# A change to a kernel

A Trainium2 kernel in raw Bass. Each change is traced through the code before it is run; then its result is given, and at the end why.

## The inputs

From the reference program:

~~~python
D_MODEL = 1024
BATCH = 1
SEQ = 512
DEPTH = 1
MIX_WIDTH = D_MODEL
SSM_WIDTH = MIX_WIDTH // 2
ATTN_WIDTH = MIX_WIDTH - SSM_WIDTH
SSM_GROUP = 16
SSM_GROUPS = SSM_WIDTH // SSM_GROUP
SSM_STATE = 64
HEAD_DIM = 64
N_HEADS = ATTN_WIDTH // HEAD_DIM
IDX_HEADS = 8
IDX_DIM = 64
TOPK_MAX = 256
QBLOCK = 32
NUM_BUCKETS = 32
MAX_DISTANCE = 128
EPS = 1e-6
DT_MIN = 1e-3
DT_MAX = 1e-1
SPLITS = (SSM_WIDTH, SSM_WIDTH, ATTN_WIDTH, ATTN_WIDTH, ATTN_WIDTH, ATTN_WIDTH,
          IDX_HEADS * IDX_DIM, IDX_DIM, IDX_HEADS)
IN_WIDTH = 2 * SSM_WIDTH + 4 * ATTN_WIDTH + IDX_HEADS * IDX_DIM + IDX_DIM + IDX_HEADS
POOL_WINDOWS = (2, 4, 8, 16)
N_POOL_GROUPS = len(POOL_WINDOWS)
POOL_GROUP = D_MODEL // 8
POOL_WIDTH = POOL_GROUP * N_POOL_GROUPS
N_HEADS_2 = D_MODEL // HEAD_DIM
N_KV_GROUPS = 2
HEADS_PER_GROUP = N_HEADS_2 // N_KV_GROUPS
ATTN_WIDTH_2 = N_HEADS_2 * HEAD_DIM
N_NSA_BRANCHES = 3
KV_WIDTH = N_NSA_BRANCHES * 2 * N_KV_GROUPS * HEAD_DIM
CMP_BLOCK = 32
def setup_inputs(seed=0):
    out = dict(first_inputs(seed))
    for name, value in second_inputs(seed + 1).items():
        if name != "x":
            out[name + "_2"] = value
    return out
def setup_inputs(seed=0):
    import zlib
    import numpy as np
    out = dict(_drawn_inputs(seed))
    spreads = {}
    factors = {'rel_bias': 4.714,
     'norm_g': 7.694,
     'b_ada': 8.0,
     'q_gain': 8.0,
     'k_gain': 8.0,
     'a_re': 64.0,
     'a_im': 64.0,
     'log_dt': 64.0,
     'b_re': 64.0,
     'b_im': 64.0,
     'c_re': 64.0,
     'c_im': 64.0,
     'w_glu': 3.007,
     'b_glu': 64.0,
     'q_norm_w_2': 38.002,
     'k_norm_w_2': 42.723,
     'cmp_b1_2': 64.0,
     'conv_b_2': 33.856,
     'attn_norm_w_2': 4.286,
     'pool_scale_2': 8.0,
     'cmp_pos_2': 5.92,
     'cmp_w1_2': 3.41,
     'ffn_norm_w_2': 8.0}
    for name, (base, spread) in spreads.items():
        noise = np.random.default_rng([zlib.crc32(name.encode()), seed]).standard_normal(out[name].shape)
        drawn = base * np.exp(spread * noise) if base else spread * noise
        out[name] = __import__('jax').numpy.asarray(drawn.astype(out[name].dtype))
    for name, factor in factors.items():
        out[name] = (out[name] * factor).astype(out[name].dtype)
    return out
~~~

## The kernel

This version passes the check below. Parts that the changes do not touch are left out, as marked.

~~~python
import math
from contextlib import ExitStack
import numpy as np
import concourse.bass as bass
from concourse import mybir
S = 512
D = 1024
KT = D // 128
TT = S // 128
NEG = -1.0e30
TAKEN = -3.0e38
EPS = 1e-6
# ... lines 13 to 20 left out
DFF = 2752
FT = -(-DFF // 128)
SQ2PI = math.sqrt(2.0 / math.pi)
def program(nc, x, c, rel_bias, norm_g, w_ada, b_ada, w_in, q_gain, k_gain, a_re, a_im, log_dt,
# ... lines 25 to 34 left out
    with ctx:
        def sem(name):
            return ctx.enter_context(nc.semaphore(name))
        ARENA = 53200
        arena = ctx.enter_context(nc.sbuf_tensor("arena", [128, ARENA], f32))
        bank = [ctx.enter_context(nc.psum_tensor(f"bank{i}", [128, 512], f32)) for i in range(8)]
        class Zone:
            def __init__(self, at, end=ARENA):
                self.at, self.end = at, end
            def take(self, words, *shape):
                a = arena[:, self.at:self.at + words]
                self.at += words
                assert self.at <= self.end, (self.at, self.end)
                if len(shape) > 1:
                    names = "abcd"[:len(shape)]
                    a = a.rearrange(f"p ({' '.join(names)}) -> p {' '.join(names)}",
                                    **{n: s for n, s in zip(names, shape)})
                return a
# ... lines 53 to 55 left out
        xrow = z.take(4096, TT, D)
# ... lines 57 to 151 left out
        OB0 = z.at
        oT2 = z.take(4096, 8, S)
        mg = z.take(4096, TT, D)
        cvw = z.take(2 * 88, 2, 4, FT)
        cvr = z.take(2 * 128, 2, 128)
        pTc = z.take(2048, TT, 512)
        w3 = arena[:, OB0 - 5120:OB0 - 1024].rearrange("p (k n) -> p k n", k=KT)
        xn2 = arena[:, OB0:OB0 + 4096].rearrange("p (a b) -> p a b", a=TT)
        kcT = arena[:, OB0 - 4096:OB0 - 4096 + 3072].rearrange("p (a g n) -> p a g n", a=2, g=3)
        kvr = arena[:, OB0:OB0 + 2048].rearrange("p (a b) -> p a b", a=TT)
        kdup = arena[:, OB0 + 2048:OB0 + 4096].rearrange("p (a b) -> p a b", a=TT)
        q2b = arena[:, OB0 + 4096:OB0 + 6144].rearrange("p (a b) -> p a b", a=TT)
        kcd = arena[:, OB0 + 6144:OB0 + 8192].rearrange("p (a b) -> p a b", a=TT)
        mT = hT
        z = Zone(BASE)
        aT = z.take(FT * 512, FT, S)
        fc = z.take(4 * 512, 2, 2, 512)
        ft = z.take(2 * 512, 2, 512)
        upS = z.take(2 * 2 * 512, 2, 2, 512)
# ... lines 171 to 177 stand in the diff
        uses = [0] * 8
        def name_proj(*names):
            for n in names:
                b = len(PROJ) % 4
                PROJ[n], PBANK[n], PUSE[n] = len(PROJ), b, uses[b]
                uses[b] += 1
        def name_aux(*names, banks=None):
            for n in names:
                b = 4 + len(AUX) % 4 if banks is None else banks
                AUX[n], ABANK[n], AUSE[n] = len(AUX), b, uses[b]
                uses[b] += 1
        def name_fill(*names, banks=7):
            for n in names:
                FILL[n], FBANK[n], FUSE[n] = len(FILL), banks, uses[banks]
                uses[banks] += 1
        def four(name):
            return [(name, t) for t in range(TT)]
# ... lines 195 to 198 left out
        name_aux("ccol", "lam", "cols", *[("x", k) for k in range(KT)], "c1", "c2", "bt0", "bt1",
                 "rb", "rb2", ("mod", 0), ("mod", 1), ("mod", 2), ("mod", 3), "cols2")
        name_proj(*four("u"), "ki", *four("qi"), *four("k"), *four("v"), *four("q"), *four("z"), *four("az"))
# ... lines 202 to 254 left out
        name_proj(*four("ya0"), *four("ya1"))
# ... lines 256 to 259 left out
        UP_ORDER = [FT - 2, FT - 1] + list(range(FT - 2))
        UP_AT = {j: n for n, j in enumerate(UP_ORDER)}
        NG = FT - 2
# ... lines 263 to 266 left out
        for j in UP_ORDER[:2]:
            for a in range(2):
                TAP[a, j] = len(TAP)
        for J in range(NG // 2 + 1):
            for a in (1, 0):
# ... lines 272 to 279 stand in the diff
            return bank[PBANK[name]]
        def abank(name):
            return bank[ABANK[name]]
        def fbank(name):
            return bank[FBANK[name]]
        def proj_ready(eng, name):
            eng.wait_ge(proj_done, PROJ[name] + 1)
        def aux_ready(eng, name):
            eng.wait_ge(aux_done, AUX[name] + 1)
# ... lines 289 to 302 left out
        def cols_of(w, k0, k1, c0, c1):
            return w[0, k0 * 128:k1 * 128, c0:c1].rearrange("(k p) n -> p k n", p=128)
# ... lines 305 to 307 left out
        def chunk(name, last, kt, n, parts):
            CHUNKS.append((name, last, kt, n, parts))
# ... lines 310 to 319 left out
        for j in range(2):
            chunk(("out", j), ("proj", (f"out{j}", 3)), KT, 512,
                  [(0, 512, lambda j=j: cols_of(w_out, 0, KT, 512 * j, 512 * j + 512))])
        def wchunk(name, last, w, kt, c0, n=512):
            chunk(name, ("proj", last), kt, n, [(0, n, lambda: cols_of(w, 0, kt, c0, c0 + n))])
# ... lines 325 to 328 left out
        chunk("c1", ("aux", ("hid", 1)), 32, 128,
# ... lines 330 to 333 left out
        chunk("yp1", ("fill", ("yp1", 3)), 4, 512, [(0, 512, lambda: cols_of(w_pool_br_2, 0, 4, 512, 1024))])
        for name, c0 in (("m10", OFF_MG + 1024), ("m11", OFF_MG + 1536)):
            chunk(name, ("fill", (name, 3)), KT, 512,
                  [(0, 512, lambda c0=c0: cols_of(w_in_2, 0, KT, c0, c0 + 512))])
# ... lines 338 to 340 left out
        wchunk("wo1", ("wo1", 3), w_o_2, KT, 512)
        for J in (FT // 2 - 1, *range(FT // 2 - 1)):
            n = 256 if J < FT // 2 - 1 else 192
            chunk(("f", J), ("proj", ("fv", FT - 1)) if J == FT // 2 - 1 else ("product", 14 * J + 14), KT, 512,
                  [(0, n, lambda J=J, n=n: cols_of(w_up_2, 0, KT, 256 * J, 256 * J + n)),
# ... lines 346 to 364 stand in the diff
            eng.wait_ge(slot_full[s], full)
            return slot_view(s, kt, n)
        u_dram = nc.dram_tensor("u_dram", (G, GC, L, NCH), f32).ap()
        y_dram = nc.dram_tensor("y_dram", (G, GC, L, NCH), f32).ap()
        rb_one_dram = nc.dram_tensor("rb_one_dram", (8, 640), f32).ap()
# ... lines 370 to 434 left out
        sz_tanh = sem("sz_tanh")
        y_skip = sem("y_skip")
        y_tanh = sem("y_tanh")
        z_done = sem("z_done")
        ys_done = sem("ys_done")
        kv1_in = sem("kv1_in")
        x_again = [sem(f"x_again{a}") for a in range(2)]
        x1_done = sem("x1_done")
        chunk_used = sem("chunk_used")
        small_in = sem("small_in")
        pw_in = sem("pw_in")
        conv_in = sem("conv_in")
        cvw_done = sem("cvw_done")
        kc_zero = sem("kc_zero")
        pooled_done = sem("pooled_done")
        kgain_done = sem("kgain_done")
        krope_done = sem("krope_done")
# ... lines 452 to 468 left out
        x2_done = sem("x2_done")
        tap_done = sem("tap_done")
        hsum_done = sem("hsum_done")
        wsum_done = sem("wsum_done")
# ... lines 473 to 478 stand in the diff
        x3_done = sem("x3_done")
        out_done = sem("out_done")
        class Steps:
            def __init__(self, eng, s):
# ... lines 483 to 500 left out
        def _(sp_):
# ... lines 502 to 511 left out
            for t in range(TT):
                sp_.dma_start(xrow[:, t, :], x[0, 128 * t:128 * t + 128, :]).then_inc(x_in[t], 16)
            ada_load(0)
            ada_load(1)
            for a, src in enumerate((b_re, b_im)):
                for half in range(2):
                    sp_.dma_start(braw[a][0:32, 1024 * half:1024 * half + 1024],
                                  src[0].rearrange("g p i -> g (p i)")).then_inc(b_in, 16)
            for a, src in enumerate((c_re, c_im, c_re)):
                sp_.dma_start(craw[:, :, a, :], src[0].rearrange("(m g) o p -> (g o) m p", g=8)).then_inc(craw_in, 16)
# ... lines 522 to 527 left out
            sp_.dma_start(wki, cols_of(w_in, 0, KT, 3584, 3656)).then_inc(wki_in, 16)
# ... lines 529 to 553 left out
            for n, (name, last, kt, cols, parts) in enumerate(CHUNKS):
# ... lines 555 to 580 left out
                    ssm_swap(3)
                if name == ("gate", 0):
                    ssm_back(3)
                if name == "kv2":
                    aux_ready(sp_, ("pv", NS1 - 1))
                    sp_.dma_start(w3, cols_of(w_in_2, 0, KT, OFF_KV, OFF_KV + 512)).then_inc(kv1_in, 16)
                if n >= 2:
                    kind, res = CHUNKS[n - 2][1]
                    if kind == "used":
                        sp_.wait_ge(chunk_used, res)
                    elif kind == "product":
                        sp_.wait_ge(product_done, res)
                    elif kind == "aux":
                        sp_.wait_ge(aux_done, AUX[res] + 1)
                    elif kind == "fill":
                        fill_ready(sp_, res)
                    else:
                        sp_.wait_ge(proj_done, PROJ[res] + 1)
                w = slot_view(n % 2, kt, cols)
                for c0, c1, src in parts:
# ... lines 601 to 617 stand in the diff
            seen = [0, 0]
            def begin_aux(name):
                assert AUX[name] == seen[0], (name, AUX[name], seen)
                seen[0] += 1
                if AUSE[name]:
                    pe.wait_ge(bank_free[ABANK[name]], AUSE[name])
                return bank[ABANK[name]]
            def begin_proj(name):
# ... lines 626 to 629 left out
                return bank[PBANK[name]]
            def one_rows(name, t, chunk_name, act, n=512):
                w = weights(pe, chunk_name)
                kt = w.shape[1]
                ps = begin_proj((name, t))
# ... lines 635 to 637 left out
                mm.then_inc(proj_done, 1)
            def one_cols(name, j, chunk_name, act):
                w = weights(pe, chunk_name)
# ... lines 641 to 645 left out
                mm.then_inc(proj_done, 1)
# ... lines 647 to 652 left out
            def turn(name, blocks, eye=None):
# ... lines 654 to 659 left out
                mm.then_inc(aux_done, 1)
# ... lines 661 to 672 left out
            def u_step(s):
                pe.wait_ge(wu_in[s], 16)
                w = slot_view(0, KT, 512)
                for k in range(4 * s, 4 * s + 4):
# ... lines 677 to 680 left out
                    for j in range(4):
# ... lines 682 to 684 left out
                        if k == KT - 1:
                            mm.then_inc(proj_done, 1)
            def mod_turn(s):
# ... lines 688 to 692 left out
                mm.then_inc(aux_done, 1)
# ... lines 694 to 697 left out
            for a in range(2):
# ... lines 699 to 701 left out
                mm.then_inc(aux_done, 1)
# ... lines 703 to 705 left out
            for name, c0, n in (("rb", 0, 512), ("rb2", 512, 128)):
                pe.matmul(begin_aux(name)[0:8, 0:n], rb_in[0:33, :], onehot[0:33, c0:c0 + n],
                          start=True, stop=True).then_inc(aux_done, 1)
# ... lines 709 to 717 left out
            def ssm_taps(q):
# ... lines 719 to 721 left out
                for a in range(2):
# ... lines 723 to 727 left out
                    mm.then_inc(aux_done, 1)
# ... lines 729 to 735 left out
            def ssm_chunks(q):
# ... lines 737 to 743 left out
                mm.then_inc(aux_done, 1)
            def ssm_out(q):
# ... lines 746 to 754 left out
                mm.then_inc(aux_done, 1)
            def rels(hp):
                for i in range(1, TT):
                    n = 128 * (i + 1)
                    for h in (2 * hp, 2 * hp + 1):
                        r = 64 * (h % 2)
                        pe.matmul(begin_aux(("rel", i, h))[:, 0:n], qiT[r:r + 64, hp, 128 * i:128 * i + 128],
                                  kiT[r:r + 64, 0:n], start=True, stop=True).then_inc(aux_done, 1)
# ... lines 763 to 766 left out
            mm.then_inc(proj_done, 1)
# ... lines 768 to 830 left out
            def pair_values(n):
# ... lines 832 to 835 left out
                for m in range(i + 1):
                    for e in range(2):
                        mm = pe.matmul(ps[64 * e:64 * e + 64, 0:128], v1[:, m, 128 * p + 64 * e:128 * p + 64 * e + 64],
                                       pT[:, n % 2, e, 128 * m:128 * m + 128], start=(m == 0), stop=(m == i),
                                       skip_group_check=True)
                mm.then_inc(aux_done, 1)
            def pair_fill(n):
                for key, k in FILL1_MM[2 * n:2 * n + 2]:
                    kind, j = key
# ... lines 845 to 852 left out
                    s_, _, kt, cols = CH[key if kind == "gate" else "glu"]
# ... lines 854 to 922 left out
            for a in range(2):
# ... lines 924 to 928 left out
                mm.then_inc(aux_done, 1)
# ... lines 930 to 944 left out
            mm.then_inc(aux_done, 1)
# ... lines 946 to 950 left out
            mm.then_inc(aux_done, 1)
# ... lines 952 to 955 left out
            for j in range(4):
                pe.matmul(begin_proj(("ypm", j))[:, :], pwS[:, j, :], plT[:, j, :], start=True, stop=True)\
                    .then_inc(proj_done, 1)
# ... lines 959 to 969 left out
            for i in range(TT + 1):
                if i < TT:
                    for odd in range(2):
# ... lines 973 to 978 left out
                        mm.then_inc(aux_done, 1)
# ... lines 980 to 998 left out
            def sub_values(n):
# ... lines 1000 to 1002 left out
                if b == 0:
                    pe.wait_ge(bank_free[ABANK[key]], AUSE[key])
                    pe.matmul(ps[:, 0:128], vbd[:, g, 128 * (p % 2):128 * (p % 2) + 128],
                              pTc[:, i, 128 * (p // 2):128 * (p // 2) + 128], start=True, stop=False,
                              skip_group_check=True)
# ... lines 1008 to 1016 left out
                else:
                    assert AUX[key] == seen[0], (key, seen)
                    seen[0] += 1
                    mm.then_inc(aux_done, 1)
            def sub_fill(n):
                for m in range(FILL_TO[n - 1] if n else 0, FILL_TO[n]):
# ... lines 1023 to 1027 left out
                    s_, _, kt, cols = CH[key[0]]
# ... lines 1029 to 1093 left out
            for a, key in enumerate(("fg", "fv")):
                up_part(a, key, FT - 2, slice(384, 512)).then_inc(proj_done, 1)
            for a, key in enumerate(("fg", "fv")):
                begin_proj((key, FT - 1))
                up_part(a, key, FT - 1, slice(0, 512)).then_inc(proj_done, 1)
            def up_group(g):
                J, a = g // 2, g % 2
# ... lines 1101 to 1104 left out
                def product(b, left, right, first):
                    ps = bank[b0 + b][:, 0:256]
                    for k in range(4):
                        mm = pe.matmul(ps, left[:, k, :], right[:, k, :], start=(first and k == 0), stop=(k == 3),
                                       skip_group_check=True)
# ... lines 1110 to 1113 left out
                else:
                    pe.wait_ge(block_done, 4 * (g - 2) + 4)
# ... lines 1116 to 1121 left out
                pe.wait_ge(pcopy_done, 4 * g + 1)
                product(0, wS[:, a, 1], hS[:, 1], False)
                pe.wait_ge(pcopy_done, 4 * g + 2)
                product(1, wS[:, a, 3], B[1][1], False)
                pe.wait_ge(pcopy_done, 4 * g + 3)
# ... lines 1127 to 1150 stand in the diff
            for a, src in ((0, a_re), (1, a_im)):
                for half in range(2):
                    act.dma_start(lraw[0:32, a, 64 * half:64 * half + 64], src[0]).then_inc(lam_in, 16)
            for at, n, src in ROWS:
                act.dma_start(colr[at:at + n, :], src).then_inc(rows_in, 16)
            aux_ready(act, "ccol")
            act.activation(silc[:, 8:16], abank("ccol")[:, 0:8], ACT.Tanh, scale=0.5).then_inc(act_tanhc, 1)
            aux_ready(act, "lam")
            act.activation(sp[:, 2:4, :], abank("lam")[:, 0:64].rearrange("p (a b) -> p a b", a=2), ACT.Copy)\
               .then_inc(afree("lam"), 1)
            for t in range(TT):
# ... lines 1162 to 1164 left out
                act.activation(sqx, xrow[:, t, :], ACT.Square, accum_out=stat[:, t:t + 1]).then_inc(sq_done, 1)
            for t in range(TT):
                act.wait_ge(root_done, t + 1)
                act.activation(xrow[:, t, :], xrow[:, t, :], ACT.Copy, scale=stat[:, t:t + 1]).then_inc(xn_done, 1)
            def h_even(k):
                act.wait_ge(mod_done, k // 4 + 1)
                act.activation(hT[:, k, :], hT[:, k, :], ACT.Identity, scale=modc[:, 8 + k:9 + k],
                               bias=modc[:, k:k + 1]).then_inc(ha_ready, 1)
            for k in range(KT):
                aux_ready(act, ("x", k))
                act.activation(hT[:, k, :], abank(("x", k))[:, :], ACT.Copy).then_inc(afree(("x", k)), 1)
# ... lines 1176 to 1186 left out
            for name, c0, n in (("rb", 0, 512), ("rb2", 512, 128)):
                aux_ready(act, name)
                act.activation(rb_row[0:8, c0:c0 + n], abank(name)[0:8, 0:n], ACT.Copy).then_inc(afree(name), 1)
            h_even(0)
            h_even(2)
            for at, n, src in ROWS2:
                act.dma_start(colr[at:at + n, :], src).then_inc(rows2_in, 16)
            for at, src in GCOLS:
                for half in range(2):
                    act.dma_start(colr[at:at + 1, 64 * half:64 * half + 64], src).then_inc(rows2_in, 16)
# ... lines 1197 to 1203 left out
            def ssm_taps(q):
                for a in range(2):
# ... lines 1206 to 1210 left out
                    act.activation(Kx[0:GC, 4 * a:4 * a + 4, 112:240],
                                   abank(("k", q, a))[0:GC, :].rearrange("p (a b) -> p a b", a=4),
                                   ACT.Copy).then_inc(afree(("k", q, a)), 1)
            def ssm_inputs(q):
                for a in range(2):
                    aux_ready(act, ("z", q, a))
                    act.activation(Wn[:, 4 * a:4 * a + 4, :],
                                   abank(("z", q, a))[:, :].rearrange("p (a b) -> p a b", a=4),
                                   ACT.Copy).then_inc(afree(("z", q, a)), 1)
# ... lines 1220 to 1222 left out
            def ssm_chunks(q):
                aux_ready(act, ("v", q))
                if q:
                    act.wait_ge(aux_done, AUX[("y", q - 1)] + 1)
                act.activation(Vb, abank(("v", q))[:, :].rearrange("p (a b) -> p a b", a=QG),
                               ACT.Copy).then_inc(afree(("v", q)), 1)
            def ssm_out(q):
# ... lines 1230 to 1232 left out
                act.activation(Yq[q], abank(("y", q))[:, :].rearrange("p (a b) -> p a b", a=QG),
                               ACT.Copy).then_inc(afree(("y", q)), 1)
            for j in range(4):
                proj_ready(act, ("u", j))
                act.activation(u[:, j, :].rearrange("p (s c) -> p s c", s=L),
                               pbank(("u", j))[:, :].rearrange("p (c s) -> p s c", s=L),
                               ACT.Copy).then_inc(pfree(("u", j)), 1)
            def qi_in(j):
                proj_ready(act, ("qi", j))
                act.activation(qiT[:, j, :], pbank(("qi", j))[:, :], ACT.Copy).then_inc(pfree(("qi", j)), 1)
# ... lines 1243 to 1245 left out
            act.activation(wiT, pbank("ki")[64:72, :], ACT.Copy).then_inc(pfree("ki"), 1)
# ... lines 1247 to 1256 left out
            def az_in(t):
                proj_ready(act, ("az", t))
                act.activation(az[:, t, :], pbank(("az", t))[:, :], ACT.Tanh, scale=0.5).then_inc(az_tanh, 1)
            def z_in(j):
                proj_ready(act, ("z", j))
                act.activation(sz[:, j, :].rearrange("p (s c) -> p s c", s=L),
                               pbank(("z", j))[:, :].rearrange("p (c s) -> p s c", s=L),
                               ACT.Tanh, scale=0.5).then_inc(sz_tanh, 1)
# ... lines 1265 to 1274 left out
            def gelu_tanh(j):
                act.wait_ge(y_skip, j + 1)
                act.activation(gt[:, j % 2, :], gt[:, j % 2, :], ACT.Tanh, scale=SQ2PI * 0.044715).then_inc(y_tanh, 1)
# ... lines 1278 to 1280 left out
            act.activation(wi, abank("wi")[:, 0:32].rearrange("p (a b) -> p a b", a=TT), ACT.Copy,
                           scale=8 ** -0.5).then_inc(afree("wi"), 1)
# ... lines 1283 to 1332 left out
            def pair_exp(n):
                i, p = SUB1[n]
                for e in range(2):
                    act.wait_ge(lg_done, 2 * n + e + 1)
                    buf = pr[:, n % 3, e, 0:128 * (i + 1)]
                    c0, c1 = 16 + 2 * (n % 2) + e, 40 + 2 * (n % 4) + e
                    act.activation(buf, buf, ACT.Exp, scale=-1.0, bias=sml[:, c0:c0 + 1],
                                   accum_out=sml[:, c1:c1 + 1]).then_inc(exp_done, 1)
            def pair_turned(n):
# ... lines 1342 to 1344 left out
                for e in range(2):
                    aux_ready(act, ("pt", n, e))
                    act.activation(pT[:, n % 2, e, 0:128 * (i + 1)], abank(("pt", n, e))[:, 0:128 * (i + 1)],
                                   ACT.Copy).then_inc(afree(("pt", n, e)), 1)
# ... lines 1349 to 1361 left out
            def many_columns_in(key, dst, ms, src=None):
                for m in ms:
                    aux_ready(act, (key, m))
                    act.activation(dst[:, m, :], abank((key, m))[:, :], ACT.Copy).then_inc(afree((key, m)), 1)
# ... lines 1366 to 1383 left out
            def up_in(j):
                proj_ready(act, ("up", j))
                act.activation(upT[:, j, :], pbank(("up", j))[:, :], ACT.Copy).then_inc(pfree(("up", j)), 1)
# ... lines 1387 to 1412 left out
            act.activation(kcmp[:, :, 0:NCMP], abank("kcm")[:, 0:64].rearrange("p (a b) -> p a b", a=2)[:, :, 0:NCMP],
                           ACT.Copy).then_inc(afree("kcm"), 1)
            tanh_rows("m00", mg, 0, (2, 3))
            for j in range(4):
                proj_ready(act, ("ypm", j))
                act.activation(ypT[:, j, :], pbank(("ypm", j))[:, :], ACT.Copy,
                               scale=colv[:, CV_PS + j:CV_PS + j + 1]).then_inc(pfree(("ypm", j)), 1)
# ... lines 1420 to 1429 left out
            def sub_exp(n):
                i, p, b = SUB2[n]
                for e in range(2):
                    act.wait_ge(lg2_done, 2 * n + e + 1)
                    buf = pr2[:, n % 3, e, 0:128 * (i + 1)]
                    c0, c1 = 16 + 2 * (n % 2) + e, 40 + 2 * (n % 4) + e
                    act.activation(buf, buf, ACT.Exp, scale=-1.0, bias=sml[:, c0:c0 + 1],
                                   accum_out=sml[:, c1:c1 + 1]).then_inc(exp2_done, 1)
            def sub_turned(n):
# ... lines 1439 to 1443 left out
                for e in range(2):
                    aux_ready(act, ("pt2", n, e))
                    act.activation(pT2[:, n % 2, e, 0:128 * (i + 1)], abank(("pt2", n, e))[:, 0:128 * (i + 1)],
                                   ACT.Copy).then_inc(afree(("pt2", n, e)), 1)
            for n in range(NS2 + 2):
# ... lines 1449 to 1452 left out
                if n < NS2:
                    for key, t in fill_ends(n):
                        if key != "yp1":
                            fill_ready(act, (key, t))
                            act.activation({"m10": row2, "m11": plT}[key][:, t, :], fbank((key, t))[:, :], ACT.Tanh,
                                           scale=0.5).then_inc(ffree((key, t)), 1)
# ... lines 1459 to 1464 left out
            def up_bias(a, j, src):
                m = src.shape[0]
                n = UP_AT[j]
                if a == 0 and n >= 2:
                    act.wait_ge(act_done, n - 1)
                act.activation(fc[0:m, n % 2, a, :], src, ACT.Identity,
                               scale=cvw[0:m, a, 2, j:j + 1], bias=cvw[0:m, a, 3, j:j + 1]).then_inc(tap_done, 1)
            def up_tanh(j, m=128):
                n = UP_AT[j]
                act.wait_ge(gatec_done, n + 1)
                act.activation(ft[0:m, n % 2, :], fc[0:m, n % 2, 0, :], ACT.Tanh, scale=0.5).then_inc(ftanh_done, 1)
            def up_copies(g):
                b0 = 4 * (1 - g % 2)
                for c, (b, n) in enumerate(((0, 1), (1, 2), (2, 3), (0, 5))):
                    act.wait_ge(product_done, 7 * g + n)
                    act.activation(upP[:, g % 2, c, :], bank[b0 + b][:, 0:256], ACT.Copy).then_inc(pcopy_done, 1)
            act.wait_ge(cvw_done, 2)
            for j, m in ((FT - 2, 128), (FT - 1, 64)):
                for a, key in enumerate(("fg", "fv")):
# ... lines 1484 to 1486 left out
            for J in range(NG // 2 + 1):
                if J:
                    for h in range(2):
                        act.wait_ge(block_done, 4 * (2 * J - 1) + 2 * h + 2)
                        up_bias(1, 2 * J - 2 + h, upS[:, 1, h, :])
                if J < NG // 2:
                    up_copies(2 * J)
                    for h in range(2):
                        act.wait_ge(block_done, 4 * (2 * J) + 2 * h + 2)
                        up_bias(0, 2 * J + h, upS[:, 0, h, :])
# ... lines 1497 to 1502 stand in the diff
            pool.dma_start(onehot[0:33, :], k_bucket).then_inc(onehot_in, 16)
            pool.dma_start(rb_in[0:32, :], rel_bias).then_inc(rb_in_s, 16)
            pool.memset(rb_in[32:33, :], 1.0).then_inc(rb_one, 1)
            pool.wait_ge(rb_one, 1)
# ... lines 1507 to 1515 left out
            def x_roots():
                for t in range(TT):
                    root(slice(t, t + 1))
# ... lines 1519 to 1522 left out
            def consts_load():
# ... lines 1524 to 1528 left out
                for a, src in enumerate(GAINS):
                    pool.dma_start(gains[:, 128 + 64 * a:192 + 64 * a], src.partition_broadcast(128)).then_inc(gains_in, 16)
            for q in range(NQ):
# ... lines 1532 to 1548 left out
                pool.sem_inc(cl_done, 1)
# ... lines 1550 to 1559 left out
                pool.sem_inc(zt_done, 1)
# ... lines 1561 to 1575 left out
                pool.sem_inc(e_done, 1)
# ... lines 1577 to 1589 left out
                pool.tensor_tensor(Vb, Vb, w2, ALU.subtract).then_inc(s_done, 1)
# ... lines 1591 to 1593 left out
            pool.dma_start(xrow[:, 0:2, :], x_rows[:, 0:2, :]).then_inc(x_again[0], 16)
# ... lines 1595 to 1606 left out
            pool.dma_start(xrow[:, 2:4, :], x_rows[:, 2:4, :]).then_inc(x_again[1], 16)
# ... lines 1608 to 1611 left out
            for a in range(2):
                for tap in range(4):
                    src = conv_w_2[0, tap] if tap < 3 else conv_b_2[0]
                    src = src[DFF * a:DFF * a + DFF]
                    r0 = FT * tap
# ... lines 1617 to 1620 left out
            def pool_mix():
                for j in range(4):
                    proj_out(pool, ("up", j))
                for j, w in enumerate((2, 4, 8, 16)):
                    src, m, flip = upT[:, j, :], 1, 0
                    while m < w:
# ... lines 1627 to 1629 left out
                        src, m, flip = dst, 2 * m, 1 - flip
# ... lines 1631 to 1633 left out
                    pool.tensor_tensor(p_, p_, upT[:, j, :], ALU.subtract).then_inc(pooled_done, 1)
            def rope(x_, cos, sin, shape):
# ... lines 1636 to 1639 left out
                lo = x_[:, :, 0:32] if len(shape) == 3 else x_[:, :, :, 0:32]
                hi = x_[:, :, 32:64] if len(shape) == 3 else x_[:, :, :, 32:64]
# ... lines 1642 to 1672 left out
        def _(v):
# ... lines 1674 to 1676 left out
            v.sem_inc(afree("ccol"), 1)
# ... lines 1678 to 1680 left out
            v.sem_inc(afree("cols"), 1)
# ... lines 1682 to 1698 left out
            def t_(n):
# ... lines 1700 to 1714 left out
            def mod_cols(s):
# ... lines 1716 to 1719 left out
                v.sem_inc(afree(("mod", s)), 1)
            def h_odd(a):
                m_ = modc[:, 8 + 4 * a:12 + 4 * a]
                step(v.scalar_tensor_tensor(m_, m_, 1.0, colv[:, CV_G + 4 * a:CV_G + 4 * a + 4], ALU.add, ALU.mult))
                v.sem_inc(mod_done, 1)
# ... lines 1725 to 1955 left out
            def fill1(kind, j):
                if kind == "gate":
                    v.wait_ge(badr_in, 16)
                    fill_ready(v, (kind, j))
                    v.tensor_tensor(gate_b[:, 512 * j:512 * j + 512], fbank((kind, j))[:, :],
                                    badr[:, 512 * j:512 * j + 512], ALU.add).then_inc(ffree((kind, j)), 1)
# ... lines 1962 to 1968 left out
            v.wait_ge(aux_done, AUX[("y", 3)] + 1)
# ... lines 1970 to 1985 left out
            def pair_normed(n):
                i, p = SUB1[n]
                cols, c0, c1 = 128 * (i + 1), 28 + 2 * (n % 2), 40 + 2 * (n % 4)
# ... lines 1989 to 2010 left out
            def row_scaled_one(dst, t):
                v.wait_ge(root_done, roots[0])
                v.tensor_scalar(dst[:, t, :], xrow[:, t, :], stat[:, t:t + 1], None, ALU.mult).then_inc(xn_done, 1)
# ... lines 2014 to 2062 left out
            for a in range(2):
# ... lines 2064 to 2067 left out
                v.sem_inc(afree(("cvt", a)), 1)
# ... lines 2069 to 2085 left out
            v.sem_inc(hid_done, 2)
# ... lines 2087 to 2102 left out
            def compressed_scores(i):
                if i >= 2:
                    v.wait_ge(aux_done, AUX[("cp", i - 2)] + 1)
# ... lines 2106 to 2146 left out
            def sub_normed(n):
                i, p, b = SUB2[n]
                cols, c0, c1 = 128 * (i + 1), 28 + 2 * (n % 2), 40 + 2 * (n % 4)
# ... lines 2150 to 2180 left out
                    v.scalar_tensor_tensor(buf[:, t, :], buf[:, t, :], 1.0, pbank((f"ya{j}", t))[:, :], ALU.add, ALU.mult)\
                        .then_inc(pfree((f"ya{j}", t)), 1)
                    proj_out(v, (f"ya{j}", t))
                    d = mg[:, t, 512 * j:512 * j + 512]
                    v.tensor_tensor(d, d, buf[:, t, :], ALU.add).then_inc(mg_done, 1)
# ... lines 2186 to 2195 stand in the diff
                v.sem_inc(pfree((f"{name}{j}", t)), 1)
            def x2_square(t):
                half_added("wo", t, 1, x2_done)
                row_square(t, aT[:, 8:10, :].rearrange("p a b -> p (a b)"))
            n_added = [0]
            half_added("wo", 0, 0, x2_done)
            half_added("wo", 1, 0, x2_done)
# ... lines 2203 to 2206 left out
            half_added("wo", 2, 0, x2_done)
# ... lines 2208 to 2211 left out
            half_added("wo", 3, 0, x2_done)
# ... lines 2213 to 2216 left out
            B11, B21 = hT[:, 0:4, 0:256], hT[:, 4:8, 0:256]
            B12, B22 = hT[:, 0:4, 256:512], hT[:, 4:8, 256:512]
# ... lines 2219 to 2224 left out
            v.tensor_tensor(hS[:, 3], B21, hS[:, 1], ALU.subtract).then_inc(hsum_done, 1)
            def weight_sums(g):
                J, a = g // 2, g % 2
# ... lines 2228 to 2230 left out
                A11, A12 = w[:, 0:4, c0:c0 + 128], w[:, 4:8, c0:c0 + 128]
                A21, A22 = w[:, 0:4, c0 + 128:c0 + 256], w[:, 4:8, c0 + 128:c0 + 256]
# ... lines 2233 to 2235 left out
                v.tensor_tensor(wS[:, a, 3], A12, wS[:, a, 1], ALU.subtract).then_inc(wsum_done, 1)
            def up_blocks(g):
                a, b0 = g % 2, 4 * (1 - g % 2)
                p35, p74, p2 = [bank[b0 + b][:, 0:256] for b in range(1, 4)]
                u2 = upP[:, a, 3, :]
# ... lines 2241 to 2243 left out
                v.tensor_tensor(upS[:, a, 0, 0:256], p2, upP[:, a, 0, :], ALU.add).then_inc(block_done, 1)
                v.wait_ge(pcopy_done, 4 * g + 4)
                v.wait_ge(product_done, 7 * g + 6)
                v.tensor_tensor(upS[:, a, 0, 256:512], u2, p35, ALU.add).then_inc(block_done, 1)
                v.tensor_tensor(upS[:, a, 1, 256:512], u2, upP[:, a, 2, :], ALU.add).then_inc(block_done, 1)
                v.wait_ge(product_done, 7 * g + 7)
                v.tensor_tensor(upS[:, a, 1, 0:256], u2, p74, ALU.add).then_inc(block_done, 1)
            def up_taps(a, j, src, m=128):
# ... lines 2252 to 2254 left out
                step(v.scalar_tensor_tensor(f_[:, 1:S], src[:, 0:S - 1], cvw[0:m, a, 1, j:j + 1], f_[:, 1:S],
                                            ALU.mult, ALU.add))
                step(v.scalar_tensor_tensor(f_[:, 2:S], src[:, 0:S - 2], cvw[0:m, a, 0, j:j + 1], f_[:, 2:S],
                                            ALU.mult, ALU.add))
                if a == 0:
                    v.sem_inc(gatec_done, 1)
            def up_act(j, m=128):
                n = UP_AT[j]
                v.wait_ge(ftanh_done, n + 1)
# ... lines 2264 to 2269 stand in the diff
                    up_taps(a, j, pbank((key, j))[0:m, :], m)
                    v.sem_inc(pfree((key, j)), 1)
                up_act(j, m)
            for J in range(NG // 2 + 1):
                if J < NG // 2:
                    weight_sums(2 * J + 1)
                if J:
                    for h in range(2):
                        up_taps(1, 2 * J - 2 + h, upS[:, 1, h, :])
                        up_act(2 * J - 2 + h)
                if J < NG // 2:
                    up_blocks(2 * J)
                    if J < NG // 2 - 1:
# ... lines 2283 to 2293 stand in the diff
        "w_pool_br_2", "w_attn_br_2", "w_o_2", "ffn_norm_w_2", "w_up_2", "conv_w_2", "conv_b_2", "w_down_2"]
def shape_constants():
    f = np.float32
    ident = np.eye(128, dtype=f)
    bucket = np.zeros((33, 640), f)
# ... lines 2299 to 2335 left out
~~~

## The check

Each version is built for the chip and then run in the instruction-level simulator with its race detector on. The run must end, and the outputs must be finite and agree with the reference within bounds. A version can fail by a data race, a semaphore race, a deadlock, NaN or inf, wrong values, a read of memory that it has not written, or a refusal by the build. The simulator fills memory that was never written with NaN and refuses most reads of bytes that still belong to an earlier tile.

## Change 1, to the kernel above

~~~diff
--- before.py
+++ after.py
@@ -171,7 +171,14 @@
         upP = z.take(2 * 4 * 256, 2, 4, 256)
         wS = z.take(2 * 4 * 512, 2, 4, 4, 128)
         hS = z.take(4 * 1024, 4, 4, 256)
+        dS = z.take(2 * 4 * 256, 2, 4, 256)
+        dT = z.take(2 * 4 * 256, 2, 4, 256)
+        z = Zone(OB0 + 8192 + 512)
+        dP = z.take(2 * 4 * 256, 2, 4, 256)
         xn3 = arena[:, BASE:BASE + 4096].rearrange("p (a b) -> p a b", a=TT)
+        def down_acc(i, name):
+            n = ("P1", "P5", "P7", "P6", "P2", "P3", "P4", "R").index(name)
+            return bank[4 * (1 - i) + n // 2][:, 256 * (n % 2):256 * (n % 2) + 256]
         PROJ, AUX, FILL = {}, {}, {}
         PBANK, ABANK, FBANK = {}, {}, {}
         PUSE, AUSE, FUSE = {}, {}, {}
@@ -272,8 +279,7 @@
                 for j in ((2 * J - 2, 2 * J - 1) if a else (2 * J, 2 * J + 1)):
                     if 0 <= j < NG:
                         TAP[a, j] = len(TAP)
-        name_aux(*four("dn0"))
-        name_proj(*four("dn1"))
+        NP = 10
         proj_done, aux_done, fill_done = sem("proj_done"), sem("aux_done"), sem("fill_done")
         bank_free = [sem(f"bank_free{b}") for b in range(8)]
         def pbank(name):
@@ -346,19 +352,14 @@
                    (256, 256 + n, lambda J=J, n=n: cols_of(w_up_2, 0, KT, DFF + 256 * J, DFF + 256 * J + n))])
         for a in range(2):
             for b in range(3):
-                last = ("used", 1 + 2 * a + b) if b < 2 else (("aux", "proj")[a], (f"dn{a}", 3))
-                if b < 2:
-                    parts = [(0, 512, lambda a=a, b=b: cols_of(w_down_2, 8 * b, 8 * b + 8, 512 * a, 512 * a + 512))]
-                else:
-                    parts = [("down", a, None)]
-                chunk(("d", a, b), last, 8 if b < 2 else 6, 512, parts)
+                chunk(("d", a, b), ("used", 3 * a + b + 1), 8 if b < 2 else 6, 512, [("down", a, b)])
         slot_full = [sem("slot0_full"), sem("slot1_full")]
         CH, count = {}, [0, 0]
         for n, (name, last, kt, cols, parts) in enumerate(CHUNKS):
             if name == "u":
                 CH[name] = (0, 0, kt, cols)
                 continue
-            count[n % 2] += 16 * (2 if parts[0][0] == "down" else len(parts))
+            count[n % 2] += 16 * ((2, 2, 4)[parts[0][2]] if parts[0][0] == "down" else len(parts))
             CH[name] = (n % 2, count[n % 2], kt, cols)
         def weights(eng, name):
             s, full, kt, n = CH[name]
@@ -473,6 +474,11 @@
         product_done = sem("product_done")
         pcopy_done = sem("pcopy_done")
         block_done = sem("block_done")
+        dsum_done = sem("dsum_done")
+        dpair_done = sem("dpair_done")
+        dlast_done = sem("dlast_done")
+        dcopy_done = sem("dcopy_done")
+        du_done = sem("du_done")
         gatec_done = sem("gatec_done")
         ftanh_done = sem("ftanh_done")
         act_done = sem("act_done")
@@ -601,17 +607,26 @@
                     if c0 is None:
                         sp_.dma_start(w[c1, :, :], src()).then_inc(slot_full[n % 2], 16)
                     elif c0 == "down":
-                        wd = w_down_2[0, 2048:DFF, 512 * c1:512 * c1 + 512]
-                        sp_.dma_start(w[:, 0:5, :], wd[0:640, :].rearrange("(k p) n -> p k n", p=128))\
-                           .then_inc(slot_full[n % 2], 16)
-                        sp_.dma_start(w[0:64, 5, :], wd[640:704, :]).then_inc(slot_full[n % 2], 16)
+                        a, b = c1, src
+                        nk = 4 if b < 2 else 2
+                        for h in range(2):
+                            r0 = 128 * (NP * h + 4 * b)
+                            sp_.dma_start(w[:, nk * h:nk * h + nk, :],
+                                          w_down_2[0, r0:r0 + 128 * nk, 512 * a:512 * a + 512]
+                                          .rearrange("(k p) n -> p k n", p=128)).then_inc(slot_full[n % 2], 16)
+                        if b == 2:
+                            for k, r0, m in ((4, 2560, 128), (5, 2688, 64)):
+                                sp_.dma_start(w[0:m, k, :], w_down_2[0, r0:r0 + m, 512 * a:512 * a + 512])\
+                                   .then_inc(slot_full[n % 2], 16)
                     else:
                         sp_.dma_start(w[:, :, c0:c1], src()).then_inc(slot_full[n % 2], 16)
-            for n in range(8):
-                a, t = n // 4, n % 4
-                sp_.wait_ge(x3_done, n + 1)
-                sp_.dma_start(out[0, 128 * t:128 * t + 128, 512 * a:512 * a + 512],
-                              xrow[:, t, 512 * a:512 * a + 512]).then_inc(out_done, 16)
+            for a in range(2):
+                for i in range(2):
+                    for h in range(2):
+                        t = i + 2 * h
+                        sp_.wait_ge(x3_done, 4 * (2 * a + i) + 2 * h + 2)
+                        sp_.dma_start(out[0, 128 * t:128 * t + 128, 512 * a:512 * a + 512],
+                                      xrow[:, t, 512 * a:512 * a + 512]).then_inc(out_done, 16)
             sp_.wait_ge(out_done, 128)
         @block.tensor
         def _(pe):
@@ -1127,24 +1142,64 @@
                 product(2, A[1][1], hS[:, 3], False)
             for g in range(NG):
                 up_group(g)
-            pe.wait_ge(block_done, 4 * (NG - 2) + 4)
+            def down_product(a, i, name, left, right, first, last):
+                mm = pe.matmul(down_acc(i, name), left, right, start=first, stop=last, skip_group_check=True)
+                if last:
+                    mm.then_inc(dlast_done, 1)
+            def down_pair(a, p):
+                n, b = NP * a + p, p // 4
+                nk = 4 if b < 2 else 2
+                if a == 0:
+                    pe.wait_ge(act_done, p + NP + 3)
+                w = weights(pe, ("d", a, b))
+                kp, kq = p - 4 * b, nk + p - 4 * b
+                first, last = p == 0, p == NP - 1
+                pe.wait_ge(dsum_done, n + 1)
+                for i in range(2):
+                    if first and a == 0:
+                        pe.wait_ge(block_done, 4 * (NG - 2 + i) + 4)
+                    lo, hi = slice(128 * i, 128 * i + 128), slice(256 + 128 * i, 384 + 128 * i)
+                    A11, A12, A22 = aT[:, p, lo], aT[:, p + NP, lo], aT[:, p + NP, hi]
+                    s_ = [dS[:, n % 2, m, lo] for m in range(4)]
+                    t_ = [dT[:, n % 2, m, :] for m in range(4)]
+                    B11, B21, B22 = w[:, kp, 0:256], w[:, kq, 0:256], w[:, kq, 256:512]
+                    if first and a:
+                        pe.wait_ge(dcopy_done, 3 * i + 3)
+                    down_product(a, i, "P1", A11, B11, first, last)
+                    down_product(a, i, "P5", s_[0], t_[0], first, last)
+                    down_product(a, i, "P7", s_[2], t_[2], first, last)
+                    if first and a:
+                        pe.wait_ge(du_done, i + 1)
+                    down_product(a, i, "P6", s_[1], t_[1], first, last)
+                    if first and a:
+                        pe.wait_ge(x3_done, 4 * i + 1)
+                    down_product(a, i, "P2", A12, B21, first, last)
+                    if first and a:
+                        pe.wait_ge(x3_done, 4 * i + 2)
+                    down_product(a, i, "P3", s_[3], B22, first, last)
+                    if first and a:
+                        pe.wait_ge(x3_done, 4 * i + 4)
+                    down_product(a, i, "P4", A22, t_[3], first, last)
+                pe.sem_inc(dpair_done, 1)
+                if p in (3, 7, 9):
+                    pe.sem_inc(chunk_used, 1)
+            def down_rest(a):
+                if a == 0:
+                    pe.wait_ge(act_done, 2)
+                w = weights(pe, ("d", a, 2))
+                for i in range(2):
+                    for k, m in ((FT - 2, 128), (FT - 1, 64)):
+                        for h, names in enumerate((("P2", "P3"), ("P4", "R"))):
+                            left = aT[0:m, k, 256 * h + 128 * i:256 * h + 128 * i + 128]
+                            for c, name in enumerate(names):
+                                pe.matmul(down_acc(i, name), left, w[0:m, k - FT + 6, 256 * c:256 * c + 256],
+                                          start=(name == "R" and m == 128), stop=(name == "R" and m == 64),
+                                          skip_group_check=True)
             for a in range(2):
-                if a:
-                    pe.wait_ge(block_done, 4 * NG)
-                banks = [(begin_aux, begin_proj)[a]((f"dn{a}", t)) for t in range(TT)]
-                for b in range(3):
-                    w = weights(pe, ("d", a, b))
-                    if a == 0:
-                        pe.wait_ge(act_done, min(8 * b + 10, FT))
-                    for t in range(TT):
-                        for k in range(8 * b, min(8 * b + 8, FT)):
-                            m = 128 if k < FT - 1 else 64
-                            mm = pe.matmul(banks[t][:, :], aT[0:m, k, 128 * t:128 * t + 128], w[0:m, k - 8 * b, :],
-                                           start=(k == 0), stop=(k == FT - 1))
-                        if b == 2:
-                            mm.then_inc((aux_done, proj_done)[a], 1)
-                    if b < 2:
-                        mm.then_inc(chunk_used, 1)
+                for p in range(NP):
+                    if p == 8:
+                        down_rest(a)
+                    down_pair(a, p)
         @block.scalar
         def _(act):
             step = Steps(act, act_step)
@@ -1497,6 +1552,13 @@
                     up_copies(2 * J + 1)
                     for h in range(2):
                         up_tanh(2 * J + h)
+            for a in range(2):
+                for i in range(2):
+                    if a:
+                        act.wait_ge(x3_done, 4 * i + 4)
+                    for n, name in enumerate(("P1", "P5", "P7")):
+                        act.wait_ge(dlast_done, 14 * a + 7 * i + n + 1)
+                        act.activation(dP[:, i, n, :], down_acc(i, name), ACT.Copy, scale=0.5).then_inc(dcopy_done, 1)
         @block.gpsimd
         def _(pool):
             step = Steps(pool, pool_step)
@@ -2186,10 +2248,6 @@
             def half_added(name, t, j, done):
                 d = xrow[:, t, 512 * j:512 * j + 512]
                 n_added[0] += 1
-                if (name, j) == ("dn", 0):
-                    aux_ready(v, ("dn0", t))
-                    v.scalar_tensor_tensor(d, abank(("dn0", t))[:, :], 0.5, d, ALU.mult, ALU.add).then_inc(done, 1)
-                    return
                 proj_ready(v, (f"{name}{j}", t))
                 v.scalar_tensor_tensor(d, pbank((f"{name}{j}", t))[:, :], 0.5, d, ALU.mult, ALU.add).then_inc(done, 1)
                 v.wait_ge(done, n_added[0])
@@ -2264,6 +2322,50 @@
                 step(v.scalar_tensor_tensor(ft[0:m, n % 2, :], ft[0:m, n % 2, :], 1.0, fc[0:m, n % 2, 0, :],
                                             ALU.add, ALU.mult))
                 v.tensor_tensor(aT[0:m, j, :], ft[0:m, n % 2, :], fc[0:m, n % 2, 1, :], ALU.mult).then_inc(act_done, 1)
+            def down_sums(n):
+                a, p = n // NP, n % NP
+                b = p // 4
+                if a == 0:
+                    v.wait_ge(act_done, p + NP + 3)
+                if n >= 2:
+                    v.wait_ge(dpair_done, n - 1)
+                w = weights(v, ("d", a, b))
+                kp, kq = p - 4 * b, (4 if b < 2 else 2) + p - 4 * b
+                A11, A12, A21, A22 = [aT[:, p + NP * c, 256 * h:256 * h + 256] for h in range(2) for c in range(2)]
+                B11, B12, B21, B22 = [w[:, k, 256 * c:256 * c + 256] for k in (kp, kq) for c in range(2)]
+                s_ = [dS[:, n % 2, m, :] for m in range(4)]
+                t_ = [dT[:, n % 2, m, :] for m in range(4)]
+                v.tensor_tensor(s_[0], A21, A22, ALU.add)
+                v.tensor_tensor(t_[0], B12, B11, ALU.subtract)
+                v.tensor_tensor(s_[2], A11, A21, ALU.subtract)
+                step(v.tensor_tensor(t_[2], B22, B12, ALU.subtract))
+                v.tensor_tensor(s_[1], s_[0], A11, ALU.subtract)
+                step(v.tensor_tensor(t_[1], t_[2], B11, ALU.add))
+                v.tensor_tensor(s_[3], A12, s_[1], ALU.subtract)
+                v.tensor_tensor(t_[3], B21, t_[1], ALU.subtract).then_inc(dsum_done, 1)
+            def down_out(a, i):
+                p1, p5, p7, u2 = [dP[:, i, n, :] for n in range(4)]
+                (x11, x12), (x21, x22) = [[xrow[:, i + 2 * h, 512 * a + 256 * c:512 * a + 256 * c + 256] for c in range(2)]
+                                          for h in range(2)]
+                n0, d0 = 14 * a + 7 * i, 4 * (2 * a + i)
+                v.wait_ge(dcopy_done, 6 * a + 3 * i + 3)
+                v.tensor_tensor(x11, x11, p1, ALU.add)
+                v.tensor_tensor(x12, x12, p5, ALU.add)
+                step(v.tensor_tensor(x22, x22, p5, ALU.add))
+                v.wait_ge(dlast_done, n0 + 4)
+                v.scalar_tensor_tensor(u2, down_acc(i, "P6"), 0.5, p1, ALU.mult, ALU.add).then_inc(du_done, 1)
+                v.wait_ge(du_done, 2 * a + i + 1)
+                v.tensor_tensor(x12, x12, u2, ALU.add)
+                step(v.tensor_tensor(p7, p7, u2, ALU.add))
+                v.tensor_tensor(x21, x21, p7, ALU.add)
+                step(v.tensor_tensor(x22, x22, p7, ALU.add))
+                v.wait_ge(dlast_done, n0 + 5)
+                v.scalar_tensor_tensor(x11, down_acc(i, "P2"), 0.5, x11, ALU.mult, ALU.add).then_inc(x3_done, 1)
+                v.wait_ge(dlast_done, n0 + 6)
+                v.scalar_tensor_tensor(x12, down_acc(i, "P3"), 0.5, x12, ALU.mult, ALU.add).then_inc(x3_done, 1)
+                v.scalar_tensor_tensor(x22, down_acc(i, "R"), 0.5, x22, ALU.mult, ALU.add).then_inc(x3_done, 1)
+                v.wait_ge(dlast_done, n0 + 7)
+                v.scalar_tensor_tensor(x21, down_acc(i, "P4"), 0.5, x21, ALU.mult, ALU.add).then_inc(x3_done, 1)
             weight_sums(0)
             for j, m in ((FT - 2, 128), (FT - 1, 64)):
                 for a, key in enumerate(("fg", "fv")):
@@ -2283,11 +2385,19 @@
                         weight_sums(2 * J + 2)
                     for h in range(2):
                         up_taps(0, 2 * J + h, upS[:, 0, h, :])
+                    if J == NG // 2 - 1:
+                        down_sums(0)
+                        down_sums(1)
                     up_blocks(2 * J + 1)
-            n_added = [0]
-            for j in range(2):
-                for t in range(TT):
-                    half_added("dn", t, j, x3_done)
+            for n in range(2, NP + 1):
+                down_sums(n)
+            down_out(0, 0)
+            down_sums(NP + 1)
+            down_out(0, 1)
+            for n in range(NP + 2, 2 * NP):
+                down_sums(n)
+            down_out(1, 0)
+            down_out(1, 1)
 _INS = ["x", "c", "rel_bias", "norm_g", "w_ada", "b_ada", "w_in", "q_gain", "k_gain", "a_re", "a_im", "log_dt",
         "b_re", "b_im", "c_re", "c_im", "d_skip", "w_glu", "b_glu", "w_out", "attn_norm_w_2", "w_in_2",
         "pool_w_2", "pool_scale_2", "q_norm_w_2", "k_norm_w_2", "cmp_pos_2", "cmp_w1_2", "cmp_b1_2", "cmp_w2_2",
~~~

### Trace

1. The diff, hunk by hunk.
 - Buffers: `dS` and `dT` (2x4x256 words each) go after `hS`. `dP` (2048 words) goes at OB0+8704. `down_acc` maps eight names onto half banks.
 - Names: the aux and proj names of `dn0`/`dn1` go, and `NP = 10` comes in.
 - Chunks: each ("d", a, b) is now a ("down", a, b) part with `chunk_used` target 3a+b+1, and 2, 2 or 4 DMAs.
 - Semaphores: dsum_done, dpair_done, dlast_done, dcopy_done, du_done.
 - Sync: the loads pair k-tiles p and p+10, with tiles 20 and 21 in the third chunk. The output stores follow new x3_done counts.
 - PE: seven products per pair and per i, plus `down_rest`.
 - ACT: copies P1, P5 and P7 into dP with scale 0.5.
 - DVE: `half_added` loses its dn branch. `down_sums` and `down_out` are added, with a new tail order.

2. Space and overlap. OB0+8192 starts cvw (176 words), then cvr (256), so pTc covers OB0+8624 to +10672, and dP covers +8704 to +10752. cvw, live in the up stage, ends at +8368, below dP. BASE and the takes that place OB0 are in omitted lines, so the end of dT cannot be placed. `take` asserts the arena end only.

3. Does `act_done >= p+13` cover the operands? UP_ORDER is 20, 21, 0..19, so j = p+10 is act number p+13. For p=0 this is 13, j=10. `down_sums(0)` and `(1)` need 13 and 14. They stand at J=9 after `up_act(17)`, which is number 20. p=9 needs 22, the last. `down_rest(0)` needs tiles 20 and 21, the first two, and waits for 2. The operands are covered.

4. Slots. (d,0,0) has f J=8 two places before it, with product target 14*8+14 = 126 = 7*18, all of groups 0..17. (d,0,1) waits for 140. (d,0,2) waits for chunk_used 1, (d,1,0) for 2, (d,1,1) for 3. The rows are 128*(10h+4b): b=0 gives tiles 0-3 and 10-13, b=1 gives 4-7 and 14-17, b=2 gives 8,9 and 18,19, then 20 and 21 at k=4,5. The reads `w[0:m, k - FT + 6]` hit 4 and 5. The counts 2, 2, 4 match the DMAs.

5. Deadlock? `down_sums(n)` waits dpair_done n-1; PE pair n waits dsum_done n+1. For n=10 the sums need 9, given by pair 8. Pair 10, i=0, needs dcopy_done 3, du_done 1 and x3_done 1, 2, 4, all from `down_out(0, 0)`. Its i=1 needs 6, 2 and 5..8 from `down_out(0, 1)`, which follows `down_sums(11)`. That needs dpair_done 10 from pair 9 and (d,1,0), gated only by chunk_used 2. Each is reachable, so no cycle appears.

6. x3_done. The DVE increments in the order x11, x12, x22, x21. The stores wait 4(2a+i)+2 for row block i and +4 for i+2. For a=1, i=1 these are 14 and 16. Row block i has both halves at +2. out_done reaches 8*16 = 128.

7. What does `dpair_done` certify? The PE line is `pe.sem_inc(dpair_done, 1)` after the last matmul, with no wait between. The matmuls carry an increment only when `last` holds, that is at p=9. The Trainium skill's PSUM page says an increment on a sequencer instruction waits only for earlier instructions to be dispatched, and is no completion signal.
 - Pair 0: fourteen matmuls read dS[:,0] and dT[:,0], then the increment makes 1.
 - `down_sums(2)` waits `dpair_done` >= 1 and writes `s_[0]` = dS[:,0,0,:] and `t_[0]`, then later `t_[3]`, which the i=1 "P4" matmul, the last in the queue, reads.
 - Does another wait order the two? act_done is DVE's own, and `weights` waits on a DMA semaphore issued earlier. Neither names the matmuls' completion. The same holds at the middle pair n=5 (sums 7).

 This is an unordered write after read.

8. `pe.sem_inc(chunk_used, 1)` at p = 3, 7, 9 has the same form. The removed line was `mm.then_inc(chunk_used, 1)`, attached to the matmul. At p=3 the value is 1, and the Sync queue starts loading (d,0,2) over (d,0,0)'s slot, whose `w[:, 3]` and `w[:, 7]` pair 3 may still be reading. The printed DVE uses of `sem_inc`, such as `v.sem_inc(gatec_done, 1)`, follow a `step(...)`. No such step stands on PE here.

9. PSUM banks. For i=0: P1 and P5 in bank 4, P7 and P6 in 5, P2 and P3 in 6, P4 and R in 7. For i=1 they sit in banks 0-3. Entry: i=0 waits block_done 4*18+4 = 76, and group 18 used banks 4-7. i=1 waits 80, group 19 on banks 0-3. The entry is sound.

10. Can ACT read a bank while PE writes it? At p=9, i=0, P1's last matmul raises dlast_done to 1 and ACT starts `down_acc(0, "P1")`, bank 4 columns 0:256. PE's next instruction writes P5 into bank 4 columns 256:512, with no wait. Both span all four quadrants. The PSUM page states that any two engines on one bank and quadrant at once collide, even at disjoint columns. P7 with P6 repeats this in bank 5. DVE reads P2 at dlast_done 5 while PE writes P3 in bank 6. For a=1, PE rewrites P2 after x3_done 1 while DVE reads P3. These are bank conflicts that nothing orders.

11. Do the written bits survive the packing? At p=0, P1 has start=True, then P5 has start=True in the same bank. The second clears the bits of the whole 2 KiB bank, so P1's p=1 matmul overwrites and pair 0 is lost. P7 and P2 lose pair 0 likewise. In `down_rest`, P4 takes tile 20, then R starts in bank 7, then P4's tile 21 overwrites: pairs 0..7 and tile 20 are lost. P1 feeds x11 directly and x12, x21 and x22 through u2. The numbers would be finite and wrong.

12. DVE chains. In `down_out` the second x12 add comes after a `step` and the du_done wait; x21 and x22 take their PSUM adds after the stepped x22 line. Each operand mix has at most one PSUM input, and ACT's PSUM source is legal. The rewrite of dP for a=1 waits x3_done 4i+4, after its last readers.

13. Ranking. The unordered reuse of dS/dT at pair 0 and the slot reload come first in the run. The P1/P5 bank conflict follows at p=9. The overwritten partial sums are certain too, but show only when outputs are compared, after a race detector would have stopped the run. The forecast is a data race, with wrong values as the outcome should the detector accept these increments and half-bank accesses.

Verdict before the run: it fails with a data race (chance of passing: 3 in 100).

### Result

The version failed with a data race.

~~~text
RaceCondition: Single-core race (core 0)
WRITE(arena) without proper synchronization with prior op READ(arena) which is PE instruction #2982, but this WRITE is only synchronized with PE instructions through #2980.
Prior Instruction I-4664 :  PE Matmult out=[dt.float32@bank4_set+256:[[512, 128], [1, 256]]] in=[dt.float32@arena_set+47072:[[53200, 128], [1, 256]], dt.float32@arena_set+45024:[[53200, 128], [1, 128]]] start_tensor_calc=True stop_tensor_calc=False tile_size=(128, 128) tile_position=(0, 0) 
Current Instruction I-10272 : DVE TensorTensor wait:S[slot0_full]>=400 out=[dt.float32@arena_set+45024:[[53200, 128], [1, 256]]] in=[dt.float32@arena_set+19680:[[53200, 128], [1, 256]], dt.float32@arena_set+24800:[[53200, 128], [1, 256]]] op=AluOpType.add 
~~~

## Trying a fix

Step 7 found this: DVE's `s_[0]` write for n=2 at 45024 reuses words that pair 0's P5 matmul, PE #2982, reads; `pe.sem_inc(dpair_done, 1)` certifies no completion. Matmul completion must carry it. Steps 8, 10 and 11 name the slot, bank and written-bit faults mended too.

~~~diff
--- before.py
+++ after.py
@@ -1144,7 +1144,10 @@
                 up_group(g)
             def down_product(a, i, name, left, right, first, last):
-                mm = pe.matmul(down_acc(i, name), left, right, start=first, stop=last, skip_group_check=True)
+                mm = pe.matmul(down_acc(i, name), left, right, start=(first and name in ("P1", "P7", "P2", "P4")),
+                               stop=last, skip_group_check=True)
                 if last:
                     mm.then_inc(dlast_done, 1)
+                elif (i, name) == (1, "P4"):
+                    mm.then_inc(dpair_done, 1)
             def down_pair(a, p):
                 n, b = NP * a + p, p // 4
@@ -1168,19 +1171,20 @@
                     down_product(a, i, "P1", A11, B11, first, last)
                     down_product(a, i, "P5", s_[0], t_[0], first, last)
-                    down_product(a, i, "P7", s_[2], t_[2], first, last)
                     if first and a:
                         pe.wait_ge(du_done, i + 1)
+                    down_product(a, i, "P7", s_[2], t_[2], first, last)
                     down_product(a, i, "P6", s_[1], t_[1], first, last)
                     if first and a:
-                        pe.wait_ge(x3_done, 4 * i + 1)
+                        pe.wait_ge(x3_done, 4 * i + 2)
                     down_product(a, i, "P2", A12, B21, first, last)
-                    if first and a:
-                        pe.wait_ge(x3_done, 4 * i + 2)
                     down_product(a, i, "P3", s_[3], B22, first, last)
                     if first and a:
                         pe.wait_ge(x3_done, 4 * i + 4)
                     down_product(a, i, "P4", A22, t_[3], first, last)
-                pe.sem_inc(dpair_done, 1)
+                if last:
+                    pe.wait_ge(dlast_done, 14 * a + 14)
+                    pe.sem_inc(dpair_done, 1)
                 if p in (3, 7, 9):
+                    pe.wait_ge(dpair_done, n + 1)
                     pe.sem_inc(chunk_used, 1)
             def down_rest(a):
@@ -1194,5 +1198,5 @@
                             for c, name in enumerate(names):
                                 pe.matmul(down_acc(i, name), left, w[0:m, k - FT + 6, 256 * c:256 * c + 256],
-                                          start=(name == "R" and m == 128), stop=(name == "R" and m == 64),
+                                          start=False, stop=(name == "R" and m == 64),
                                           skip_group_check=True)
             for a in range(2):
@@ -1558,5 +1562,5 @@
                         act.wait_ge(x3_done, 4 * i + 4)
                     for n, name in enumerate(("P1", "P5", "P7")):
-                        act.wait_ge(dlast_done, 14 * a + 7 * i + n + 1)
+                        act.wait_ge(dlast_done, 14 * a + 7 * i + (2, 2, 4)[n])
                         act.activation(dP[:, i, n, :], down_acc(i, name), ACT.Copy, scale=0.5).then_inc(dcopy_done, 1)
         @block.gpsimd
@@ -2360,10 +2364,9 @@
                 v.tensor_tensor(x21, x21, p7, ALU.add)
                 step(v.tensor_tensor(x22, x22, p7, ALU.add))
-                v.wait_ge(dlast_done, n0 + 5)
+                v.wait_ge(dlast_done, n0 + 6)
                 v.scalar_tensor_tensor(x11, down_acc(i, "P2"), 0.5, x11, ALU.mult, ALU.add).then_inc(x3_done, 1)
-                v.wait_ge(dlast_done, n0 + 6)
                 v.scalar_tensor_tensor(x12, down_acc(i, "P3"), 0.5, x12, ALU.mult, ALU.add).then_inc(x3_done, 1)
+                v.wait_ge(dlast_done, n0 + 7)
                 v.scalar_tensor_tensor(x22, down_acc(i, "R"), 0.5, x22, ALU.mult, ALU.add).then_inc(x3_done, 1)
-                v.wait_ge(dlast_done, n0 + 7)
                 v.scalar_tensor_tensor(x21, down_acc(i, "P4"), 0.5, x21, ALU.mult, ALU.add).then_inc(x3_done, 1)
             weight_sums(0)
~~~

`dpair_done` now rises on the last matmul of a pair, or after `dlast_done` 14a+14, and `chunk_used` follows it. One start per bank lets the partner overwrite cleared bits; readers wait for both halves. The totals of both counters stay, and each new wait names work already issued, so no cycle appears. The remaining risks are the unprinted placement of `dT` against `cvw`, and the simulator's handling of a first write without start. Chance of passing: 77 in 100.

The patched version passed the check.

The pass confirms that the race is gone; the patched version was not run on a chip. The patch cures it but makes PE wait for its own matmuls at p = 3, 7 and 9. At p = 9 a `sem_inc` after a wait serves too. "each new wait names work already issued" is false: ACT's raised count can await P5 before its issue. The start and bank hunks were not tested alone.

## Why change 1 failed

The Trainium skill's PSUM page gives the rule: a semaphore increment signals a matmul's completion when it is attached to that matmul, while a sequencer instruction waits only for dispatch. The old `mm.then_inc(chunk_used, 1)` was attached and protected the slots; the `dS` and `dT` reuse is new. A chip can be harmed: operands may be overwritten while a matmul still reads them (not run).

The trace in hindsight. Step 7 decided it. Its "fourteen matmuls read dS[:,0] and dT[:,0]" is false: of the fourteen, P1 and P2 read neither, so ten read one or both. Step 8's "printed DVE uses of `sem_inc`... follow a `step(...)`" is too wide: in `half_added` a `wait_ge` stands before it, and others follow left-out lines. Step 5's "all from `down_out(0, 0)`" is false for `dcopy_done` 3, which ACT's copies raise; `dcopy_done` 6 likewise comes from ACT and not from `down_out(0, 1)`.

The failing run settles the `dS` race only. The slot reload, the bank overlaps of step 10 and the lost sums of step 11 were not reported, and the patched version mends all three at once, so its pass does not show which of them the check would have reported. Step 2's end of `dT` rested on left-out lines.

To carry over. When a change signals that operand buffers or weight slots are free after matmuls, check that the increment is attached to the last matmul reading them or to a later one, sits on a drain, or follows a wait for that completion, and is not a bare `sem_inc`. When two accumulators share a bank, check also which matmuls start and whether one engine reads one half while another engine reads or writes the other.
